# Macaron transformer block: two gated feed-forward halves around an attention mixer

A Trainium2 kernel in Tile, and a series of changes to it. Each change is traced through the code, then its result is given.

The kernel runs a feed-forward half, an attention mixer, a second feed-forward half and a final norm over 512 columns, with the activations kept in eight SBUF blocks `x[0]` to `x[7]`. A weight product is three `F32R` matmuls over high and low parts; ScalarE and VectorE split the weights into places of `w_all`. In `ffn`, the hidden blocks from `n1` on are taken in pairs, as the seven half-width products of `SEVEN` in four PSUM banks (the up blocks of the first pair apart). `pipeline` keeps loads, splits, products and follow-up steps in a heap ordered by time, rank and push count, and emits them in that order; TensorE always keeps it, and VectorE and ScalarE keep it inside `pipeline`. Tiles of one tag, such as "ptb" with two slots and "raw" with three, take over a slot once the old tile's last reader is done.

## The inputs

The reference program's inputs, by name, type and shape:

~~~text
x: float32 [1, 512, 1024]
ffn1_norm: float32 [1, 1024]
ffn1_w_gate: float32 [1, 1024, 2816]
ffn1_w_up: float32 [1, 1024, 2816]
ffn1_w_down: float32 [1, 2816, 1024]
mix_norm: float32 [1, 1024]
w_in: float32 [1, 1024, 3072]
lambda_q1: float32 [1, 64]
lambda_k1: float32 [1, 64]
lambda_q2: float32 [1, 64]
lambda_k2: float32 [1, 64]
subln_gain: float32 [1, 128]
w_out: float32 [1, 1024, 1024]
ffn2_norm: float32 [1, 1024]
ffn2_w_gate: float32 [1, 1024, 2816]
ffn2_w_up: float32 [1, 1024, 2816]
ffn2_w_down: float32 [1, 2816, 1024]
rel_bias: float32 [32, 16]
final_norm: float32 [1024]
~~~

## The kernel

This version passes the check below. Parts that the changes do not touch are left out, as marked.

~~~python
import heapq
import math
from contextlib import ExitStack
import numpy as np
import concourse.bacc as _bacc
import concourse.bass as bass
import concourse.tile as _tile
from concourse import mybir
from concourse._compat import with_exitstack
from concourse.bass_utils import run_bass_kernel_spmd as _run
from concourse.masks import make_identity
F32 = mybir.dt.float32
F32R = mybir.dt.float32r
I32 = mybir.dt.int32
AF = mybir.ActivationFunctionType
ALU = mybir.AluOpType
AX = mybir.AxisListType
P = 128
S = 512
D = 1024
FF = 2816
KD = D // P
JF = FF // P
HD = 64
NQ = S // P
EPS = 1e-6
LAM0 = 0.8 - 0.6 * math.exp(-0.3 * 0)
NB = 32
MAXD = 2048
RL = 640
BIG = 1.0e30
LAM_MAX = 1.0e30
WARM = 7
DIRECT = (0, 7)
EARLY = (5, 3)
PAIRED = (6, 4)
PLAIN = 6
SEVEN = (("a11", "w", "b11"), ("s3", "z", "t3"), ("s2", "x", "t2"), ("a12", "w", "b21"),
         ("s1", "y", "t1"), ("a22", "x", "t4"), ("s4", "y", "b22"))
LAST_SEVEN = SEVEN[:4] + (SEVEN[5], SEVEN[4], SEVEN[6])
PAIR_SLOTS = ((6, 7, 16, 17, 18, 19, 20), (28, 29, 30, 31, 32, 33, 21),
              (34, 35, 36, 37, 38, 39, 40), (41, 42, 12, 13, 43, 14, 15))
GROUP_SUMS = (((8, 9), (10, 11), (8, 9), (10, 11)), ((8, 9), (10, 11), (0, 1), (2, 3)))
STEP, PLAIN_STEP = 1410, 4080
HS = S // 2
ODD = 8
F32_MAX = 3.4028234e38
PSUM = bass.MemoryType.PSUM
DRAM = bass.MemoryType.DRAM
OFF = [0, 128, 384, 768]
@with_exitstack
def tile_macaron(ctx: ExitStack, tc, xs, xT, wf, wgu1, wst1, wd1, wdg1, wqk, wv, wo, wgu2, wst2, wd2,
                 wdg2, lams, relb, onehot, addc, out):
    nc = tc.nc
    V, A, G, T = nc.vector, nc.scalar, nc.gpsimd, nc.tensor
    ctx.enter_context(tc.manual_schedule(engines={mybir.EngineType.PE}))
    cp = ctx.enter_context(tc.tile_pool(name="cp", bufs=1))
    sl = ctx.enter_context(tc.tile_pool(name="sl", bufs=1))
    tp = ctx.enter_context(tc.tile_pool(name="tp", bufs=2))
    wp = ctx.enter_context(tc.tile_pool(name="wp", bufs=3))
    sp = ctx.enter_context(tc.tile_pool(name="sp", bufs=4))
    pp = ctx.enter_context(tc.tile_pool(name="pp", bufs=4, space=PSUM))
    dp = ctx.enter_context(tc.tile_pool(name="dp", bufs=1, space=DRAM))
    def slot(i, nm, dt=F32):
        return sl.tile([P, S], dt, tag=f"slot{i}", name=nm)
    def mm_bank(nm):
        return pp.tile([P, S], F32, tag="mm", name=nm, bufs=4)
    cp.tile([P, 96], F32, tag="pad", name="pad")
    xh = [cp.tile([P, S], F32R, tag=f"xh{k}", name=f"xh{k}") for k in range(KD)]
    xl = [cp.tile([P, S], F32R, tag=f"xl{k}", name=f"xl{k}") for k in range(KD)]
    sq = cp.tile([P, S], F32, tag="sq", name="sq")
    ones_m = cp.tile([P, P], F32, tag="ones", name="ones_m")
    ident = cp.tile([P, P], F32, tag="ident", name="ident")
    x = [None] + [cp.tile([P, S], F32, tag=f"x{k}", name=f"x{k}")[:] for k in range(1, KD)]
    x0 = sp.tile([P, S + 4 * KD + 1], F32, tag="x0", name="x0", bufs=1)
    sm = x0[:, S:]
    x[0] = x0[:, :S]
    w_all = wp.tile([P, 6 * 1024 + ODD], F32R, tag="w", name="w", bufs=1)
    w_used = [0]
    def w_place(shift=0):
        o = w_used[0] % 3 * 1024 + shift
        w_used[0] += 1
        return w_all[:, o:o + 1024], w_all[:, 3072 + o:4096 + o]
    def load_w(src, nm, n=1024, shift=0):
        raw = wp.tile([P, 1024], F32, tag="raw", name=f"raw_{nm}")
        nc.sync.dma_start(raw[:, :n], src)
        return (raw, *w_place(shift))
    def split_w(raw, h, l, a, b):
        A.copy(h[:, a:b], raw[:, a:b])
        V.tensor_tensor(l[:, a:b], raw[:, a:b], h[:, a:b].bitcast(F32), op=ALU.subtract)
    def get_w(src, nm, n=1024, shift=0):
        raw, h, l = load_w(src, nm, n, shift)
        split_w(raw, h, l, 0, n)
        return h, l
    def mm3(po, wh, wl, mh, ml, first, last, on=False):
        T.matmul(po, wh, mh, start=first, stop=False, skip_group_check=on)
        T.matmul(po, wh, ml, start=False, stop=False, skip_group_check=on)
        T.matmul(po, wl, mh, start=False, stop=last, skip_group_check=on)
    def gain(norm, k):
        return sm[:, norm * KD + k:norm * KD + k + 1]
    def split_x(k, norm, h, l, both=False):
        g = gain(norm, k)
        if both:
            A.activation(h[:, :256], x[k][:, :256], AF.Copy, scale=g)
            V.tensor_scalar_mul(h[:, 256:], x[k][:, 256:], g)
        else:
            A.activation(h[:], x[k], AF.Copy, scale=g)
        V.scalar_tensor_tensor(l[:], x[k], g, h[:].bitcast(F32), op0=ALU.mult, op1=ALU.subtract)
    def early_x(nm):
        return ([slot(28 + k, f"eh{nm}{k}", F32R) for k in range(KD)],
                [slot(36 + k, f"el{nm}{k}", F32R) for k in range(KD)])
    def square_x(k):
        if k == 0:
            A.activation(sq[:], x[k], AF.Square)
        else:
            t = tp.tile([P, S], F32, tag="ob", name=f"sqt{k}")
            A.activation(t[:], x[k], AF.Square)
            G.tensor_tensor(sq[:], sq[:], t[:], op=ALU.add)
    def rsqrt_steps(v, n, nm):
        yi = sp.tile([P, n], I32, tag=f"yi{n}", name=f"yi_{nm}")
        t = sp.tile([P, n], F32, tag=f"yt{n}", name=f"yt_{nm}")
        y = yi[:].bitcast(F32)
        def guess():
            V.tensor_single_scalar(yi[:], v.bitcast(I32), 1, op=ALU.logical_shift_right)
            V.tensor_scalar(yi[:], yi[:], -1.0, float(0x5F3759DF), op0=ALU.mult, op1=ALU.add)
        def newton():
            V.scalar_tensor_tensor(t[:], y, -0.5, y, op0=ALU.mult, op1=ALU.mult)
            V.tensor_tensor(t[:], t[:], v, op=ALU.mult)
            V.scalar_tensor_tensor(y, t[:], 1.5, y, op0=ALU.add, op1=ALU.mult)
        return y, [guess, newton, newton, newton]
    def rsqrt_small(v, n, nm):
        y, steps = rsqrt_steps(v, n, nm)
        for f in steps:
            f()
        return y
    def rstd(nm, res):
        def means():
            ps = pp.tile([P, S], F32, tag="s", name=f"st_{nm}", bufs=2)
            for i in range(NQ):
                T.matmul(ps[:, i:i + 1], sq[:, i * P:(i + 1) * P], ones_d[:, 0:1],
                         start=True, stop=True)
            v = sp.tile([P, NQ], F32, tag="nv", name=f"nv_{nm}")
            V.tensor_scalar_add(v[:], ps[:, :NQ], EPS)
            y = rsqrt_small(v[:], NQ, nm)
            col = res["col"] = sp.tile([P, NQ], F32, tag="rcol", name=f"rcol_{nm}")
            V.tensor_copy(col[:], y)
            dg = res["dg"] = tp.tile([P, S], F32, tag="ptb", name=f"dg_{nm}")
            for i in range(NQ):
                V.tensor_scalar_mul(dg[:, i * P:(i + 1) * P], ident[:], col[:, i:i + 1])
        def spread():
            pb = pp.tile([P, S], F32, tag="s", name=f"bc_{nm}", bufs=2)
            T.matmul(pb[:], ones_m[:], res["dg"][:], start=True, stop=True)
            bc = res["bc"] = cp.tile([P, S], F32, tag="rbc", name=f"rbc_{nm}")
            V.tensor_copy(bc[:], pb[:])
        return means, spread
    def ffn(wgu, wst, wd, wdg, n0, n1, norm, early, res, nm, hooks, ended, first=None,
# ... lines 157 to 160 left out
        def activated(j, t):
            h = ah[j] = slot(j, f"ah{nm}{j}", F32R)
            l = al[j] = slot(JF + j, f"al{nm}{j}", F32R)
            A.copy(h[:], t[:])
            V.tensor_tensor(l[:], t[:], h[:].bitcast(F32), op=ALU.subtract)
        def gate(j, pg, pu):
            t1 = tp.tile([P, S], F32, tag="ptb", name=f"t1{nm}{j}")
            if j < n0:
# ... lines 169 to 171 left out
                t2 = tp.tile([P, S], F32, tag="ob", name=f"t2{nm}{j}")
# ... lines 173 to 178 left out
        def normed_x(p):
            for k in (2 * p, 2 * p + 1):
                n = slot(8 + k, f"nx{nm}{k}")
                nx.append(n)
                V.scalar_tensor_tensor(n[:], x[k], gain(norm, k), res["bc"][:],
                                       op0=ALU.mult, op1=ALU.mult)
                A.copy(xh[k][:], n[:])
                V.tensor_tensor(xl[k][:], n[:], xh[k][:].bitcast(F32), op=ALU.subtract)
        def t_places():
            rows = [tp.tile([P, 5 * HS], F32R, tag=f"pr{p % 2}", name=f"tt{nm}{p}")
                    for p in range(4)]
            more = tp.tile([P, 12 * HS], F32R, tag="tx", name=f"tx{nm}", bufs=1)
            tl.extend(t[:, :4 * HS] for t in rows)
            th.extend(more[:, 4 * p * HS:4 * (p + 1) * HS] for p in range(3))
            th.append([t[:, 4 * HS:] for t in rows])
        def normed_t(p):
# ... lines 195 to 204 left out
            for i, t in enumerate((t0, t1)):
                c = slice(i * S, (i + 1) * S)
                if p < 3:
                    A.copy(th[p][:, c], t[:])
                    V.tensor_tensor(tl[p][:, c], t[:], th[p][:, c].bitcast(F32), op=ALU.subtract)
                else:
                    for q, u in enumerate((u0, u1)):
                        h = th[p][2 * i + q]
                        A.copy(h, t[:, u])
                        V.tensor_tensor(tl[p][:, i * S + q * HS:i * S + (q + 1) * HS], t[:, u],
                                        h.bitcast(F32), op=ALU.subtract)
        def up(j):
            wh, wl = up_w[j]
            pu = ups[j] = pp.tile([P, S], F32, tag="t", name=f"pu{nm}{j}", bufs=2)
            for k in range(KD):
                o = k // 2 * P + k % 2 * 4 * P
                o = slice(o, o + P)
                mm3(pu[:], wh[:, o], wl[:, o], xh[k][:], xl[k][:], k == 0, k == KD - 1)
                yield k
        def up_weights(j):
            up_w[j] = get_w(wst[j - n1][1], f"su{nm}{j}")
        ups, up_w = {}, {}
        left, right = slice(0, HS), slice(HS, S)
        units = [("g", n1)]
        for j in range(n1 + 2, PLAIN + 8, 2):
            units += [("g", j), ("u", j)]
        units += [("p", m) for m in range(5)] + [("d", 0, m) for m in range(0, KD, 2)]
        for j in range(PLAIN + 8, JF, 2):
            units += [("g", j), ("u", j)]
        units += [("p", m) for m in range(5, KD)] + [("d", 1, m) for m in range(0, KD, 2)]
        ops, begin, starts, now = [], {}, [], 0
        for u in units:
            begin[u] = len(ops)
            seven = LAST_SEVEN if last is not None and u == units[-1] else SEVEN
            for o in (("p",),) if u[0] == "p" else seven:
                ops.append((u, o))
# ... lines 241 to 243 left out
        def rows(u):
            if u[0] == "d":
                return wdg[u[1], u[2]], wdg[u[1], u[2] + 1]
            return [wst[u[1] + i - n1][int(u[0] == "u")] for i in range(2)]
        def sum_slots(u):
            if u[0] == "d":
                return GROUP_SUMS[u[1]][u[2] // 2]
            if u == units[0]:
                return PAIR_SLOTS[0][:2]
            if u[1] == PLAIN + 8:
                return GROUP_SUMS[0][u[0] == "u"]
            o = 2 if u[0] == "g" else 4
            return PAIR_SLOTS[(u[1] - PLAIN) // 2 % 4][o:o + 2]
        sums, raws, second, made, half, g, hs = {}, {}, {}, {}, [], {}, {}
        def weight_sums(u):
            r0, r1 = rows(u)
            a11, a21, a22 = r0[:, :512], r1[:, :512], r1[:, 512:]
            sums[u] = []
            for i, (a, b) in enumerate(((a21, a22), (a11, a21))):
                t = slot(sum_slots(u)[i], f"s{2 * i + 1}{nm}{'_'.join(map(str, u))}")
                nc.sync.dma_start(t[:], a)
                nc.gpsimd.dma_start(t[:], b, accum_op=ALU.add)
                sums[u].append(t)
        def load(u):
            raws[u] = []
            whole = [wd[u[1]]] if u[0] == "p" else [rows(u)[0], rows(u)[1][:, 512:]]
            for a in whole:
                t = wp.tile([P, 1024], F32, tag="raw", name=f"raw{len(raws[u])}{nm}{u[0]}")
                nc.sync.dma_start(t[:, :a.shape[-1]], a)
                raws[u].append(t)
        def source(t):
            u, o = ops[t]
            r0 = raws[u][0]
            if o[0] == "p":
                return r0[:, :PLAIN * P]
            return {"a11": r0[:, :512], "a12": r0[:, 512:], "a22": raws[u][-1][:, :512],
                    "s1": sums[u][0][:], "s3": sums[u][1][:], "s2": second.get(u),
                    "s4": second.get(u)}[o[0]]
        def total(t):
            u, o = ops[t]
            r0 = raws[u][0]
            if o[0] == "s2":
                s2 = second[u] = tp.tile([P, S], F32, tag="ob", name=f"s2{nm}{t}")[:]
                V.tensor_tensor(s2, sums[u][0][:], r0[:, :512], op=ALU.add)
            else:
                V.tensor_tensor(second[u], r0[:, 512:], second[u], op=ALU.add)
        def high(t):
            u, o = ops[t]
            if o[0] == "p":
                half.clear()
                h, l = w_place()
                made[t] = h[:, :PLAIN * P], l[:, :PLAIN * P]
            else:
                if not half:
                    h, l = w_place(ODD)
                    half.extend([(h[:, :512], l[:, :512]), (h[:, 512:], l[:, 512:])])
# ... lines 300 to 302 left out
            A.copy(made[t][0], source(t))
        def low(t):
            h, l = made[t]
            V.tensor_tensor(l, source(t), h.bitcast(F32), op=ALU.subtract)
        def moving(u, block):
            if u[0] == "d":
                return [hs[PLAIN + 8 * u[1] + 2 * p][block] for p in range(4)]
            if block[0] == "b":
                k, c = int(block[1]) - 1, (left, right)[int(block[2]) - 1]
                return [(xh[2 * p + k][:, c], xl[2 * p + k][:, c]) for p in range(4)]
            i = ("t1", "t3", "t4", "t2").index(block)
            c = slice(i * HS, (i + 1) * HS)
            return [(th[p][i] if p == 3 else th[p][:, c], tl[p][:, c]) for p in range(4)]
        events, count = [], [0]
        def at(time, rank, f, *a):
            count[0] += 1
            heapq.heappush(events, (time, rank, count[0], f, a))
        def put(time, f, *a):
            at(time, 0, f, *a)
        def run(until):
            while events and events[0][0] <= until:
                _, _, _, f, a = heapq.heappop(events)
                f(*a)
        def add(o, a, b):
            V.tensor_tensor(o, a, b, op=ALU.add)
        def mul(o, a, b):
            V.tensor_tensor(o, a, b, op=ALU.mult)
        def less(o, a, b):
            V.tensor_tensor(o, a, b, op=ALU.subtract)
        def stt(o, a, f, b, op1):
            V.scalar_tensor_tensor(o, a, f, b, op0=ALU.mult, op1=op1)
        def product(t):
            u, o = ops[t]
            h, l = made.pop(t)
            if o[0] == "p":
                m = u[1]
                po = mm_bank(f"pd{nm}{m}")
                for k in range(PLAIN):
                    c = slice(k * P, (k + 1) * P)
                    mm3(po[:], h[:, c], l[:, c], ah[k][:], al[k][:], k == 0, k == PLAIN - 1)
                put(starts[t + 1], stt, x[m], po[:], 0.5, x[m], ALU.add)
                return
            if t == begin[u]:
                made[u] = {}
                for b, tag in zip("wxyz", bank_tags(u)):
                    made[u][b] = pp.tile([P, S], F32, tag=tag, name=f"p{b}{u[0]}{nm}{t}",
                                         bufs=4 if tag == "mm" else 2)[:, :HS]
            banks = made[u]
            seeded = o[0] not in ("a11", "s3")
            for p, mv in enumerate(moving(u, o[2])):
                c = slice(p * P, (p + 1) * P)
                mm3(banks[o[1]], h[:, c], l[:, c], *mv, not seeded and p == 0, p == 3, seeded)
            if o[0] == "a11":
                put(starts[t + 1], A.copy, banks["x"], banks["w"])
            elif o[0] == "s2":
                put(starts[t + 1], A.copy, banks["y"], banks["x"])
            elif u[0] == "d":
                down_step(starts[t + 1], u, o[0], banks)
            else:
                pair_step(starts[t + 1], u, o[0], banks)
        def bank_tags(u):
            seq = [v for v in units if v[0] != "p"]
            n = seq.index(u)
            return ("mm",) * 4 if n == 0 or n % 2 else ("s", "t", "t", "s")
        def pair_step(t, u, o, banks):
            j = u[1]
            pw, px, py, pz = (banks[b] for b in "wxyz")
            p7 = (sq if u[0] == "u" else res["bc"])[:, left]
            if o == "s3":
                put(t, A.copy, p7, pz)
            elif u[0] == "g":
                if o == "a12":
                    def first_block():
                        g[j] = [tp.tile([P, S], F32, tag="ptb", name=f"g{r}{nm}{j}")
                                for r in range(2)]
                        A.activation(g[j][0][:, left], pw, AF.Silu)
                    put(t, first_block)
                    if j == n1:
                        put(t + STEP, lambda: mul(g[j][0][:, left], ups[j][:, left],
                                                  g[j][0][:, left]))
                    return
                if o == "s2":
                    return
                g0, g1 = g[j]
                if o == "s1":
                    put(t, add, g1[:, right], py, p7)
                elif o == "a22":
                    put(t, add, g1[:, left], px, p7)
                    put(t + STEP * (j > n1),
                        lambda: A.activation(g1[:], g1[:], AF.Silu, scale=-1.0))
                elif o == "s4":
                    put(t, A.activation, g0[:, right], py, AF.Silu)
                    if j == n1:
                        put(t, mul, g1[:], ups[j + 1][:], g1[:])
                        put(t + STEP, mul, g0[:, right], ups[j][:, right], g0[:, right])
                        kept(j, t, t - 2 * STEP, t + STEP)
            else:
                g0, g1 = g[j]
                if o == "a12":
                    put(t, mul, g0[:, left], pw, g0[:, left])
                elif o == "s1":
                    put(t, add, sq[:, right], py, p7)
                elif o == "a22":
                    put(t, add, sq[:, left], px, p7)
                    put(t, stt, g1[:], sq[:], -1.0, g1[:], ALU.mult)
                elif o == "s4":
                    put(t, mul, g0[:, right], py, g0[:, right])
                    kept(j, t - STEP, t - 3 * STEP, t)
        def kept(j, t1, t0, t2):
            g0, g1 = g[j]
            def cast(o, a):
                A.copy(o, a)
            def rest(o, a, h):
                V.tensor_tensor(o, a, h.bitcast(F32), op=ALU.subtract)
            def parts(t, h, l, a):
                put(t, cast, h, a)
                put(t + STEP, rest, l, a, h)
            if j < PLAIN:
                for r, t in ((1, t1), (0, t2)):
                    h = ah[j + r] = slot(j + r, f"ah{nm}{j + r}", F32R)
                    l = al[j + r] = slot(JF + j + r, f"al{nm}{j + r}", F32R)
                    parts(t + STEP, h[:], l[:], g[j][r][:])
                return
            places = [lambda n=n, i=i: slot(i, f"h{n}{nm}{j}", F32R)
                      for n, i in enumerate(PAIR_SLOTS[(j - PLAIN) // 2 % 4])]
            t = {}
            def b11():
                t["b"] = places[0]()
                A.copy(t["b"][:, left], g0[:, left])
            def b2():
                t["h2"] = places[1]()
                A.copy(t["h2"][:], g1[:])
            def b2_rest():
                t["l2"] = places[2]()
                rest(t["l2"][:], g1[:], t["h2"][:])
            def t0_parts():
                t["h0"] = places[3]()
                A.copy(t["h0"][:], g0[:])
            def t0_rest():
                t["l0"] = places[4]()
                rest(t["l0"][:], g0[:], t["h0"][:])
            def t1_parts():
                t["h1"] = places[5]()
                A.copy(t["h1"][:], g1[:])
            def t1_rest():
                t["l1"] = places[6]()
                rest(t["l1"][:], g1[:], t["h1"][:])
                b = hs[j] = {"b11": (t["b"][:, left], t["b"][:, right])}
                for n, i, c in (("b21", 2, left), ("b22", 2, right), ("t1", 0, left),
                                ("t3", 0, right), ("t4", 1, left), ("t2", 1, right)):
                    b[n] = t[f"h{i}"][:, c], t[f"l{i}"][:, c]
            put(t0 + STEP, b11)
            put(t0 + 2 * STEP, lambda: rest(t["b"][:, right], g0[:, left], t["b"][:, left]))
            put(t1 + STEP, b2)
            n = max(t1, t2) + STEP
            put(n, b2_rest)
            put(n, less, g0[:, left], g0[:, left], g0[:, right])
            put(n, less, g0[:, right], g1[:, right], g0[:, right])
            put(n + STEP, t0_parts)
            put(n + STEP, stt, g1[:, right], g1[:, right], -1.0, g0[:, left], ALU.subtract)
            put(n + STEP, stt, g1[:, left], g1[:, right], -1.0, g1[:, left], ALU.subtract)
            put(n + STEP, t1_parts)
            put(n + 2 * STEP, t0_rest)
            put(n + 2 * STEP, t1_rest)
        def down_step(t, u, o, banks):
            _, group, m = u
            pw, px, py, pz = (banks[b] for b in "wxyz")
            p7 = res["bc"][:, left]
            x0_, x1_ = x[m], x[m + 1]
            if o == "s3":
                put(t, A.copy, p7, pz)
                for c in (left, right):
                    put(t + STEP, stt, x1_[:, c], p7, -0.5, x1_[:, c], ALU.add)
            elif o == "a12":
                put(t, stt, x0_[:, left], pw, 0.5, x0_[:, left], ALU.add)
            elif o == "s1":
                put(t, stt, x1_[:, right], py, -0.5, x1_[:, right], ALU.add)
            elif o == "a22":
                put(t, stt, x1_[:, left], px, -0.5, x1_[:, left], ALU.add)
            else:
                put(t, stt, x0_[:, right], py, 0.5, x0_[:, right], ALU.add)
            if last is not None and u == units[-1]:
                last(t, o, put)
            elif group == 1 and o in ("a22", "s4"):
                ended(m + (o == "a22"), t, put)
        def pipeline():
            seen = {}
            for t, (u, o) in enumerate(ops):
                if o[0] == "p":
                    at(starts[t] - 2 * PLAIN_STEP, 1, load, u)
                    at(starts[t] - 2 * STEP, 3, high, t)
                    at(starts[t] - STEP, 2.5, low, t)
                else:
                    if t == begin[u]:
                        if u != units[0]:
                            time, s0 = starts[t] - 14 * STEP, sum_slots(u)
                            if s0 in seen:
                                time = max(time, starts[begin[seen[s0]] + 2])
                            seen[s0] = u
                            at(time, 1, weight_sums, u)
                        at(starts[t] - 7 * STEP, 1.5, load, u)
                    if o[0] in ("s2", "s4"):
                        at(starts[t] - 5 * STEP, 2, total, t)
                    at(starts[t] - 4 * STEP, 3, high, t)
                    at(starts[t] - 3 * STEP, 2.5, low, t)
                at(starts[t], 4, product, t)
            if bias is not None:
                at(starts[begin["p", 5]], 5, bias[0])
                at(starts[begin["d", 1, 0] + 2], 5, bias[1])
            up_weights(n1 + 1)
            for i in range(2):
                for k in up(n1 + i):
                    prepared(n1 + i, k)
                    run((8 * i + k - 15) * 680)
            run(1 << 40)
        j0 = 0
        if first is not None:
            j0 = 2
            due += first
# ... lines 522 to 524 left out
        def prepared(j, k):
            if (j, k) in prepare:
                f, p = prepare[j, k]
                f(p)
        order = ExitStack()
        for j in range(j0, n1):
# ... lines 531 to 534 left out
            if j == 2 and first is not None:
                pg, pu = [pp.tile([P, S], F32, tag="t", name=f"p{c}{nm}2", bufs=2) for c in "gu"]
# ... lines 537 to 539 left out
            for hf in range(2):
                wh, wl = get_w(wgu[j, hf], f"gu{nm}{j}_{hf}")
                for kk in range(4):
# ... lines 543 to 547 left out
                    if (j, k) in hooks:
                        hooks[j, k]()
                        while due and "bc" in res:
                            gate(*due.pop(0))
                    if (j, k) == (n1 - 1, 5):
                        up_weights(n1)
                    prepared(j, k)
                    if (j, k) == (n0, 0):
                        weight_sums(units[0])
            due.append((j, pg, pu))
            while due and "bc" in res:
                gate(*due.pop(0))
        with order, tc.manual_schedule(engines={mybir.EngineType.DVE, mybir.EngineType.Activation}):
            pipeline()
    G.memset(ones_m[:], 1.0)
    ones_d = sp.tile([P, 1], F32, tag="onesd", name="ones_d", bufs=1)
    G.memset(ones_d[:], 1.0 / D)
    one = sp.tile([P, 1], F32, tag="one", name="one", bufs=1)
    A.copy(one[:], ones_d[:])
    warm = pp.tile([P, S], F32, tag="s", name="warm", bufs=2)
# ... lines 568 to 572 left out
    def add_square(k):
        V.tensor_tensor(sq[:], sq[:], sqts[k][:], op=ALU.add)
    with tc.manual_schedule(engines={mybir.EngineType.DVE, mybir.EngineType.Activation}):
        for t in range(4):
            raw = wp.tile([P, 1024], F32, tag="raw", name=f"raw_f{t}")
# ... lines 578 to 605 left out
    dt_ = dp.tile([16, RL], F32, name="bias_rows")
    bias_in = []
    def bias_load():
        oh = tp.tile([P, 1280], F32, tag="pr0", name="oh")[:NB, :RL]
        nc.gpsimd.dma_start(oh, onehot)
        rb = sp.tile([NB, 16], F32, tag="rb", name="rb", bufs=1)
        nc.gpsimd.dma_start(rb[:], relb)
        ac = tp.tile([P, 1280], F32, tag="pr1", name="ac")[:16, :RL]
        nc.gpsimd.dma_start(ac, addc)
        bias_in.extend([oh, rb, ac])
    def bias_rows():
        oh, rb, ac = bias_in
        bv = tp.tile([P, 1280], F32, tag="pr0", name="bv")[:16, :RL]
        for c0 in (0, 320):
            pb = pp.tile([P, S], F32, tag="s", name=f"pbias{c0}", bufs=2)
            T.matmul(pb[:16, :320], rb[:], oh[:, c0:c0 + 320], start=True, stop=True)
            V.tensor_tensor(bv[:, c0:c0 + 320], ac[:, c0:c0 + 320], pb[:16, :320],
                            op=ALU.subtract)
        nc.gpsimd.dma_start(dt_[:], bv)
    def strip(h, i):
        b = slot(8 + i, f"strip{h}")
        ap = dt_[h:h + 1, :]
        nc.sync.dma_start(b[:], bass.AP(tensor=ap.tensor, offset=ap.offset,
                                        ap=[[1, P], [1, S]]))
        return b
    n1 = {}
    means, spread = rstd("n1", n1)
    means()
    def squared(m, t, put):
        if m == 1:
            put(t + STEP, A.activation, sq[:], x[m], AF.Square)
            return
        sqt = {}
        def square():
            sqt[0] = tp.tile([P, S], F32, tag="ptb", name=f"sqd{m}")
            A.activation(sqt[0][:], x[m], AF.Square)
        put(t + STEP, square)
        put(t + 2 * STEP, lambda: V.tensor_tensor(sq[:], sq[:], sqt[0][:], op=ALU.add))
    def to_mixer(m, t, put):
        g = gain(1, m)
        put(t + STEP, lambda: A.activation(xh[m][:], x[m], AF.Copy, scale=g))
        squared(m, t, put)
        put(t + 2 * STEP, lambda: V.scalar_tensor_tensor(xl[m][:], x[m], g, xh[m][:].bitcast(F32),
                                                  op0=ALU.mult, op1=ALU.subtract))
    ffn(wgu1, wst1, wd1, wdg1, EARLY[0], PAIRED[0], 0, early, n1, "a", {(2, 2): spread}, to_mixer,
        firsts, (bias_load, bias_rows))
    lt = tp.tile([P, S], F32, tag="ob", name="lt")[:, :4 * HD].rearrange("p (a d) -> p a d", a=4)
    nc.gpsimd.dma_start(lt.rearrange("p a d -> p (a d)"), lams.to_broadcast([P, 4 * HD]))
    lp = tp.tile([P, S], F32, tag="ob", name="lp")[:, :2 * HD].rearrange("p (a d) -> p a d", a=2)
    V.tensor_tensor(lp, lt[:, 0:2, :], lt[:, 2:4, :], op=ALU.mult)
    ls = sp.tile([P, 2], F32, tag="lme", name="ls", bufs=1)
    V.reduce_sum(ls[:], lp, axis=AX.X)
    A.activation(ls[:], ls[:], AF.Exp)
    nlam = sp.tile([P, 1], F32, tag="nlam", name="nlam", bufs=1)
    V.tensor_tensor(nlam[:], ls[:, 1:2], ls[:, 0:1], op=ALU.subtract)
    V.tensor_scalar_add(nlam[:], nlam[:], -LAM0)
    keep = sp.tile([P, 1], F32, tag="keep", name="keep", bufs=1)
    V.tensor_tensor(keep[:], nlam[:], nlam[:], op=ALU.subtract)
    V.tensor_scalar(nlam[:], nlam[:], LAM_MAX, -LAM_MAX, op0=ALU.min, op1=ALU.max)
    V.tensor_tensor(nlam[:], nlam[:], keep[:], op=ALU.add)
    kap = sp.tile([P, 1], F32, tag="kap", name="kap", bufs=1)
    V.tensor_scalar_mul(kap[:], nlam[:], -1.0)
    V.tensor_tensor(kap[:], kap[:], nlam[:], op=ALU.max)
    V.tensor_scalar_max(kap[:], kap[:], 1.0)
    V.reciprocal(kap[:], kap[:])
    kap_eps = sp.tile([P, 1], F32, tag="kape", name="kap_eps", bufs=1)
    V.tensor_scalar(kap_eps[:], kap[:], EPS, kap[:], op0=ALU.mult, op1=ALU.mult)
    kap_top = sp.tile([P, 1], F32, tag="kapt", name="kap_top", bufs=1)
    V.tensor_scalar(kap_top[:], kap[:], F32_MAX, kap[:], op0=ALU.mult, op1=ALU.mult)
    sub8 = sp.tile([P, 1], F32, tag="sub8", name="sub8", bufs=1)
    V.tensor_scalar_mul(sub8[:], sm[:, 4 * KD:4 * KD + 1], 1.0 - LAM0)
    plan = ["q0", "v0", "q1", "v1", "q2", "q3", "q4", "v2", "q5", "q6", "v3", "q7"]
    v_end = [8 * plan.index(f"v{u // 2}") + 8 for u in range(8)]
    at = {}
    def put(t, rank, f, *a):
        at.setdefault(t, []).append((rank, f, a))
    units, chunks = [], []
    held = {}
    def unit(src, nm):
        units.append((src, nm))
        return len(units) - 1
    loaded, ready, later = {}, {}, []
    def load(n):
        if n < len(units) and n not in loaded:
            loaded[n] = load_w(*units[n])
            ready[n] = loaded[n][1:]
    def high(n, c):
        raw, h, l = loaded[n]
        A.copy(h[:, c:c + 512], raw[:, c:c + 512])
    def low(n, c):
        raw, h, l = loaded[n]
        V.tensor_tensor(l[:, c:c + 512], raw[:, c:c + 512], h[:, c:c + 512].bitcast(F32),
                        op=ALU.subtract)
    def prep(n, now=False):
        if n >= len(units):
            return
        load(n)
        for c in (0, 512):
            if now:
                split_w(*loaded[n], c, c + 512)
            else:
                later.append((lambda c=c: high(n, c), lambda c=c: low(n, c)))
    def ahead(n):
        prep(n + 2)
        load(n + 3)
        return ready[n]
    vt = {}
    def v_chunks(qr):
# ... lines 714 to 716 left out
        def chunk(c):
# ... lines 718 to 723 left out
            wh, wl = ready[us[kh]]
            xs = slice(i * P, (i + 1) * P)
            for k in range(4 * kh, 4 * kh + 4):
                o = (k % 4) * 256
# ... lines 728 to 730 left out
            if kh == 1:
                if hf == 0:
                    vt[vi, i] = slot(vi * 4 + i, f"v{vi}{i}")
                A.activation(vt[vi, i][:, hf * 256:hf * 256 + 256], po, AF.Copy,
                             scale=held["col"][:, i:i + 1])
            if c == 7:
                ahead(us[1])
        return [lambda c=c: chunk(c) for c in range(2 * NQ)]
    qk = {}
    lo, hi = slice(0, 64), slice(64, 128)
    def qk_chunks(u):
        us = [unit(wqk[u, hf], f"qk{u}{hf}") for hf in range(2)]
# ... lines 743 to 752 left out
        def tiles():
            b0 = 31 + (u % 2) * 6
            qk[u] = [slot(b0 + i, f"{n}{u}", F32R)
                     for i, n in enumerate(("q0", "q1", "k0", "k1", "l0", "l1"))]
            return qk[u]
        def scaled():
            tq = st["tq"] = slot(28, f"tq{u}")
            tk = st["tk"] = slot(30, f"tk{u}")
            V.scalar_tensor_tensor(tq[:], st["pq"][:], -(HD ** -0.5), held["bc"][:],
                                   op0=ALU.mult, op1=ALU.mult)
            V.tensor_tensor(tk[:], st["pk"][:], held["bc"][:], op=ALU.mult)
            return tq, tk
        def evac_q():
            q0, q1, k0, k1, l0, l1 = tiles()
            tq, tk = scaled()
            A.copy(k0[lo, :], tk[lo, :])
            A.copy(k1[hi, :], tk[hi, :])
            A.copy(q0[lo, :], tq[lo, :])
            A.copy(q1[hi, :], tq[hi, :])
        def evac_k():
            q0, q1, k0, k1, l0, l1 = qk[u]
            tq, tk = st["tq"], st["tk"]
            def other_half(t, a, b):
                nc.sync.dma_start(t[b, :].bitcast(F32), t[a, :].bitcast(F32))
            other_half(k0, lo, hi)
            other_half(k1, hi, lo)
            for a, b, kx, lx in ((lo, hi, k0, l0), (hi, lo, k1, l1)):
                V.tensor_tensor(lx[a, :], tk[a, :], kx[a, :].bitcast(F32), op=ALU.subtract)
                other_half(lx, a, b)
            for a, b, qx in ((lo, hi, q0), (hi, lo, q1)):
                V.tensor_tensor(qx[b, :], tq[a, :], qx[a, :].bitcast(F32), op=ALU.subtract)
        def evac_now():
            q0, q1, k0, k1, l0, l1 = tiles()
            tq, tk = scaled()
            for a, b, qx, kx, lx in ((lo, hi, q0, k0, l0), (hi, lo, q1, k1, l1)):
                A.copy(qx[a, :], tq[a, :])
                V.tensor_tensor(qx[b, :], tq[a, :], qx[a, :].bitcast(F32), op=ALU.subtract)
                A.copy(kx[a, :], tk[a, :])
                A.copy(kx[b, :], tk[a, :])
                V.tensor_tensor(lx[a, :], tk[a, :], kx[a, :].bitcast(F32), op=ALU.subtract)
                A.copy(lx[b, :], lx[a, :].bitcast(F32))
        e = 8 * plan.index(f"q{u}") + 7
        if u in DIRECT:
            put(e, 11, evac_now)
        else:
            put(e, 11, evac_q)
            put(e + 1, 11, evac_k)
        return [lambda k=k: chunk(k) for k in range(KD)]
    mh, ml = [None] * KD, [None] * KD
    def attention(u, s):
        diff = u < 4
        st = {}
        def begin():
            st["b"] = [strip(2 * u + m, (u % 2) * 2 + m) for m in range(2)]
            st["pr"] = [tp.tile([P, 1280], F32, tag=f"pr{m}", name=f"pr{u}{m}") for m in range(2)]
            for n in ("mx", "ls", "rl"):
                st[n] = sp.tile([P, 2, NQ], F32, tag=n, name=f"{n}{u}")
            for n in ("cc", "cs", "ss"):
                st[n] = sp.tile([P, NQ], F32, tag=n, name=f"{n}{u}")
        def score(m, i):
# ... lines 813 to 816 left out
            ps = pp.tile([P, S], F32, tag="s", name=f"sc{u}{m}{i}", bufs=2)
# ... lines 818 to 836 left out
        def turn(m, i):
            w = (i + 1) * P
            pt = pp.tile([P, S], F32, tag="t", name=f"pt{u}{m}{i}", bufs=2)
            for k in range(i + 1):
                T.transpose(pt[:, k * P:(k + 1) * P],
                            st["pr"][m][:, OFF[i] + k * P:OFF[i] + (k + 1) * P], ident[:])
            ptb = tp.tile([P, S], F32, tag="ptb", name=f"ptb{u}{m}{i}", bufs=2)
            A.copy(ptb[:, :w], pt[:, :w])
            st["ptb", m, i] = ptb
# ... lines 846 to 854 left out
        def squares():
            ob_ = tp.tile([P, S], F32, tag="ob", name=f"ob{u}")
            ob = st["ob"] = ob_[:].rearrange("p (i d) -> p i d", i=NQ)
            if diff:
                V.tensor_scalar_mul(st["cs"][:], st["rl"][:, 0, :], kap[:])
                for i in range(NQ):
                    A.activation(ob[:, i, :], st["po3"][:, i, :], AF.Square,
                                 scale=st["cs"][:, i:i + 1], accum_out=st["ss"][:, i:i + 1])
        def mean():
            f = st["f"] = sp.tile([P, NQ, 1], F32, tag="f", name=f"f{u}")
            f2 = st["f2"] = f[:].rearrange("p i o -> p (i o)")
            ss = st["ss"]
            V.scalar_tensor_tensor(f2, ss[:], kap_top[:], st["cs"][:], op0=ALU.is_le, op1=ALU.mult)
            V.tensor_scalar(ss[:], ss[:], 1.0 / P, kap_eps[:], op0=ALU.mult, op1=ALU.add)
            st["y"], st["rs"] = rsqrt_steps(ss[:], NQ, f"a{u}")
        def scale(a=0, b=NQ):
            po3, ob = st["po3"][:, a:b], st["ob"][:, a:b]
            if diff:
# ... lines 873 to 880 left out
        def finish():
            ot = pp.tile([P, S], F32, tag="t", name=f"ot{u}", bufs=2)
# ... lines 883 to 891 left out
        def finish_low():
            h, l, ot = mh[u], ml[u], st["ot"]
            if diff:
                V.scalar_tensor_tensor(l[:], ot[:], sub8[:], h[:].bitcast(F32),
                                       op0=ALU.mult, op1=ALU.subtract)
            else:
                V.tensor_tensor(l[:], ot[:], h[:].bitcast(F32), op=ALU.subtract)
# ... lines 899 to 931 left out
    WO = 3
    wo_units = [unit(wo[m], f"wo{m}") for m in range(KD)]
    wo_ps = {}
    def wo_mm(m, ks):
        wh, wl = ready[wo_units[m]]
        for k in ks:
            o = k * P
            mm3(wo_ps[m][:], wh[:, o:o + P], wl[:, o:o + P], mh[k][:], ml[k][:],
                k == 0, k == KD - 1)
    def wo_chunk(m, c):
        if c == 0:
            if m + 2 < WO:
                prep(wo_units[m] + 2)
            wo_ps[m] = mm_bank(f"pwo{m}")
        wo_mm(m, range(2 * c, 2 * c + 2))
# ... lines 947 to 979 left out
    def wo_end(m):
        V.tensor_tensor(x[m], wo_ps[m][:], x[m], op=ALU.add)
        split_x(m, 2, early[0][m], early[1][m])
        square_x(m)
# ... lines 984 to 995 left out
    eps = sp.tile([P, 1], F32, tag="eps", name="eps", bufs=1)
    G.memset(eps[:], EPS)
    root = sp.tile([P, 1], F32, tag="root", name="root", bufs=1)
# ... lines 999 to 1014 left out
    def final_means(hh):
        ps = pp.tile([P, S], F32, tag="mm", name=f"st_n4{hh}", bufs=4)
# ... lines 1017 to 1021 left out
        y = sp.tile([P, n], F32, tag="ly", name=f"ly{hh}")
        t = sp.tile([P, n], F32, tag="lt", name=f"lt{hh}")
# ... lines 1024 to 1028 left out
        dg = fin["dg", hh] = tp.tile([P, S], F32, tag="ptb", name=f"dgl{hh}")
        for i in range(n):
            V.tensor_scalar_mul(dg[:, i * P:(i + 1) * P], ident[:], y[:, i:i + 1])
    def final_spread(hh):
        pb = fin["pb", hh] = pp.tile([P, S], F32, tag="mm", name=f"bcl{hh}", bufs=4)
        T.matmul(pb[:, :HS], ones_m[:], fin["dg", hh][:, :HS], start=True, stop=True)
    def final_out(hh, pairs):
        c = slice(hh * HS, (hh + 1) * HS)
        pb = fin["pb", hh]
        for g2 in pairs:
            y = cp.tile([P, S], F32, tag=f"xh{hh * 4 + g2}", name=f"y{hh}{g2}")
# ... lines 1040 to 1049 left out
    def final_end():
        final_spread(0)
        final_out(0, range(1))
        final_means(1)
        final_out(0, range(1, 4))
        final_spread(1)
        final_out(1, range(4))
# ... lines 1057 to 1060 left out
_INS = ["xs", "xT", "wf", "wgu1", "wst1", "wd1", "wdg1", "wqk", "wv", "wo", "wgu2", "wst2", "wd2", "wdg2",
        "lams", "relb", "onehot", "addc"]
_OUT_SHAPE = [D, S]
def _bucket(n):
    n = np.maximum(n, 0)
    ex = NB // 2
    nf = np.maximum(n, 1).astype(np.float32)
    large = ex + (np.log(nf / np.float32(ex)) / np.float32(math.log(MAXD / ex))
                  * np.float32(NB - ex)).astype(np.int32)
    large = np.minimum(large, NB - 1)
    return np.where(n < ex, n, large)
# ... lines 1072 to 1081 left out
def kernel(x, ffn1_norm, ffn1_w_gate, ffn1_w_up, ffn1_w_down, mix_norm, w_in,
# ... lines 1083 to 1085 left out
    def pair_tiles(l, r):
        n = l.shape[1] // P
        t = np.stack([a(l).reshape(2, 4, P, n, P), a(r).reshape(2, 4, P, n, P)], axis=0)
        return np.ascontiguousarray(t.transpose(4, 1, 3, 2, 0, 5)).reshape(n, 2, P, 1024)
    def col_tiles(w):
        k = w.shape[0] // P
        n = w.shape[1] // P
        return np.ascontiguousarray(a(w).reshape(k, P, n, P).transpose(2, 1, 0, 3)).reshape(n, P, k * P)
    def block_tiles(g, u, n):
        t = np.stack([col_tiles(w)[n:].reshape(JF - n, P, KD, P) for w in (g, u)], axis=1)
        t = np.concatenate([t[:, :, :, 0::2], t[:, :, :, 1::2]], axis=3)
        return np.ascontiguousarray(t).reshape(JF - n, 2, P, KD * P)
    def group_tiles(w):
        t = w[:, :, PLAIN * P:].reshape(KD, P, 2, 4, 2, P)
        return np.ascontiguousarray(t.transpose(2, 0, 1, 4, 3, 5)).reshape(2, KD, P, 8 * P)
# ... lines 1101 to 1136 left out
    args = [nc.dram_tensor(n + "_dram", arrays[n].shape, mybir.dt.from_np(arrays[n].dtype),
                           kind="ExternalInput").ap() for n in _INS]
    args.append(nc.dram_tensor("out_0_dram", _OUT_SHAPE, F32, kind="ExternalOutput").ap())
# ... lines 1140 to 1144 left out
~~~

## The check

Each version is built for the chip and then run in the instruction-level simulator with its race detector on. The run must end, and the outputs must be finite and agree with the reference within bounds. A version can fail by a data race (a PSUM bank conflict among them), a semaphore race, a deadlock, NaN or inf, wrong values, a read of memory that it has not written, or a refusal by the build. The simulator fills memory that was never written with NaN and refuses most reads of bytes that still belong to an earlier tile. Tile gives a tile its slot at its first write; tiles of one tag take their slots in the order in which the code first writes them, while other ready work may be reordered; a deadlock over slots is found when the kernel is built.

## Change 1, to the kernel above

~~~diff
--- before.py
+++ after.py
@@ -368,6 +368,12 @@
             j = u[1]
             pw, px, py, pz = (banks[b] for b in "wxyz")
             p7 = (sq if u[0] == "u" else res["bc"])[:, left]
+            def silu(r, c, p, scale=1.0):
+                if r not in g.setdefault(j, {}):
+                    g[j][r] = tp.tile([P, S], F32, tag="ptb", name=f"g{r}{nm}{j}")
+                A.activation(g[j][r][:, c], p, AF.Silu, scale=scale)
+            def times_up(r, c):
+                mul(g[j][r][:, c], ups[j + r][:, c], g[j][r][:, c])
             if o == "s3":
                 put(t, A.copy, p7, pz)
             elif u[0] == "g":
@@ -409,7 +415,7 @@
                     put(t, mul, g0[:, right], py, g0[:, right])
                     kept(j, t - STEP, t - 3 * STEP, t)
         def kept(j, t1, t0, t2):
-            g0, g1 = g[j]
+            g0, g1 = g[j][0], g[j][1]
             def cast(o, a):
                 A.copy(o, a)
             def rest(o, a, h):
@@ -454,16 +460,17 @@
             put(t0 + STEP, b11)
             put(t0 + 2 * STEP, lambda: rest(t["b"][:, right], g0[:, left], t["b"][:, left]))
             put(t1 + STEP, b2)
-            n = max(t1, t2) + STEP
-            put(n, b2_rest)
+            n = max(t1, t2)
             put(n, less, g0[:, left], g0[:, left], g0[:, right])
-            put(n, less, g0[:, right], g1[:, right], g0[:, right])
-            put(n + STEP, t0_parts)
-            put(n + STEP, stt, g1[:, right], g1[:, right], -1.0, g0[:, left], ALU.subtract)
-            put(n + STEP, stt, g1[:, left], g1[:, right], -1.0, g1[:, left], ALU.subtract)
-            put(n + STEP, t1_parts)
-            put(n + 2 * STEP, t0_rest)
-            put(n + 2 * STEP, t1_rest)
+            put(n + STEP, b2_rest)
+            put(n + STEP, less, g0[:, right], g1[:, right], g0[:, right])
+            put(n + 2 * STEP, t0_parts)
+            put(n + 2 * STEP, stt, g1[:, right], g1[:, right], -1.0, g0[:, left], ALU.subtract)
+            put(n + 2 * STEP, stt, g1[:, left], g1[:, right], -1.0, g1[:, left], ALU.subtract)
+            at(n + 3 * STEP, 5, t1_parts)
+            late = 2 * STEP * (j > n1)
+            at(n + 3 * STEP + late, 1, t0_rest)
+            at(n + 4 * STEP + late, 1, t1_rest)
         def down_step(t, u, o, banks):
             _, group, m = u
             pw, px, py, pz = (banks[b] for b in "wxyz")
@@ -490,8 +497,8 @@
             for t, (u, o) in enumerate(ops):
                 if o[0] == "p":
                     at(starts[t] - 2 * PLAIN_STEP, 1, load, u)
-                    at(starts[t] - 2 * STEP, 3, high, t)
-                    at(starts[t] - STEP, 2.5, low, t)
+                    at(starts[t] - 3 * STEP, 3, high, t)
+                    at(starts[t] - 2 * STEP, 2.5, low, t)
                 else:
                     if t == begin[u]:
                         if u != units[0]:
@@ -499,6 +506,8 @@
                             if s0 in seen:
                                 time = max(time, starts[begin[seen[s0]] + 2])
                             seen[s0] = u
+                            if u == ("g", PLAIN + 10):
+                                time += STEP
                             at(time, 1, weight_sums, u)
                         at(starts[t] - 7 * STEP, 1.5, load, u)
                     if o[0] in ("s2", "s4"):
~~~

In `kept` the first subtraction moves one `STEP` earlier and later parts move later, "p" ops are split one `STEP` earlier, one `weight_sums` is delayed, and two uncalled helpers appear. Two things are to be checked: whether `t0_rest` and `t1_rest` read their "ptb" tiles before the next pair's first writes need those slots, and whether the `w_all` columns written for "p" ops have no product still to come.

In the first `ffn`, `n1` is 6. Counted in `STEP`s from op 0, `kept` is called from "s4", op 6, with `t2` = 8, so `n` = 8. `late` is 0, so `t0_rest` stands at 11 and `t1_rest` at 12, both rank 1. The next pair starts at op 7: its "a12", op 10, puts `first_block` at 11, and its "s1", op 11, puts `add` into `g1[:, right]` at 12 with rank 0, ahead of `t1_rest`.

Both run on VectorE under `manual_schedule`; the Trainium skill, "TensorE: Matmul & The Clock Gate", calls DVE strict FIFO. "ptb" has two slots. `t0_rest` frees one, and the new `g0` takes it. The old `g1` holds the other until `t1_rest` reads it. The `add` waits for that slot and `t1_rest` waits behind the `add`, so the circle closes. Later `low` and `total` calls, which would free "raw" tiles, stand behind the same `add`.

`w_place` rotates three places and two block ops share one. A first "p" op's place was last handed to op `t - 4` or an earlier one, whose product precedes `high`.

Verdict: it deadlocks.

Result: the version deadlocked.

~~~text
DeadlockException: Deadlock detected!
Tile raw1ag_1081 (needed by I-1082, InstDMACopy from kernel.py::272) is waiting for a slot of tag 'raw' of pool 'wp' (bufs=3); all of that tag's slots are held by raw0ag_1079, raw0au_937, raw1au_939.
Tile g1a8_1017 (needed by I-1039, InstTensorTensor from kernel.py::327) is waiting for a slot of tag 'ptb' of pool 'tp' (bufs=2); all of that tag's slots are held by g0a8_1016, g1a6_876.
If the tiles on a line above must be live at the same time, raise bufs= for their tag or give some of them another tag.
  line 1149, in kernel: with _tile.TileContext(nc) as tc:
~~~

## Change 2, to the kernel above

This one passes the check and is taken as given; a later change starts from it.

~~~diff
--- before.py
+++ after.py
@@ -490,8 +490,8 @@
             for t, (u, o) in enumerate(ops):
                 if o[0] == "p":
                     at(starts[t] - 2 * PLAIN_STEP, 1, load, u)
-                    at(starts[t] - 2 * STEP, 3, high, t)
-                    at(starts[t] - STEP, 2.5, low, t)
+                    at(starts[t] - 3 * STEP, 3, high, t)
+                    at(starts[t] - 2 * STEP, 2.5, low, t)
                 else:
                     if t == begin[u]:
                         if u != units[0]:
~~~

## Change 3, to the kernel above

~~~diff
--- before.py
+++ after.py
@@ -632,7 +632,7 @@
     means, spread = rstd("n1", n1)
     means()
     def squared(m, t, put):
-        if m == 1:
+        if m == 0:
             put(t + STEP, A.activation, sq[:], x[m], AF.Square)
             return
         sqt = {}
~~~

In `squared`, the block whose square is written straight into `sq`, rather than added to it, becomes block 0 instead of block 1. Two things are to be checked: whether block 0 is the first that `ended` passes on in `down_step`, so that `sq` ends with all eight squares, and whether `pair_step` has finished with `sq` as `p7` before the first square touches it.

`down_step` calls `ended(m + (o == "a22"), t, put)` for "a22" and "s4", and `SEVEN` lists "a22" ahead of "s4". The blocks are therefore passed on as 1, 0, 3, 2, 5, 4, 7, 6. With `t` the time given for block 1, its square now goes to a "ptb" tile at `t + STEP` and is added to `sq` at `t + 2 * STEP`. Block 0 comes one op later with `t + STEP`, so its `A.activation, sq[:], x[m], AF.Square` also falls at `t + 2 * STEP`.

Time and rank tie, so the push count decides: the add was pushed first and is emitted first. The activation then overwrites all of `sq`. The square of block 1 is gone and six more are added, so `sq` ends with seven of eight.

`pair_step` last uses `sq` in the "u" unit of `j` = 20. Three "p" ops and most of a "d" unit lie between that and the first square, so it has finished. Its leftover sums are wiped together with block 1. `means` reduces `sq`, so the norm comes out with too small a sum.

Verdict: it gives wrong values.

Result: the version gave wrong values.

~~~text
output 0 (1, 512, 1024): relative error 1.377e-01 (under 2e-2 is asked for); farthest at (0, 44, 660): -1.8966827392578125 for -0.5345319509506226
~~~

## Change 4, on top of change 2

~~~diff
--- before.py
+++ after.py
@@ -368,36 +368,34 @@
             j = u[1]
             pw, px, py, pz = (banks[b] for b in "wxyz")
             p7 = (sq if u[0] == "u" else res["bc"])[:, left]
+            def silu(r, c, p, scale=1.0):
+                if r not in g.setdefault(j, {}):
+                    g[j][r] = tp.tile([P, S], F32, tag="ptb", name=f"g{r}{nm}{j}")
+                A.activation(g[j][r][:, c], p, AF.Silu, scale=scale)
+            def times_up(r, c):
+                mul(g[j][r][:, c], ups[j + r][:, c], g[j][r][:, c])
             if o == "s3":
                 put(t, A.copy, p7, pz)
             elif u[0] == "g":
                 if o == "a12":
-                    def first_block():
-                        g[j] = [tp.tile([P, S], F32, tag="ptb", name=f"g{r}{nm}{j}")
-                                for r in range(2)]
-                        A.activation(g[j][0][:, left], pw, AF.Silu)
-                    put(t, first_block)
                     if j == n1:
-                        put(t + STEP, lambda: mul(g[j][0][:, left], ups[j][:, left],
-                                                  g[j][0][:, left]))
-                    return
-                if o == "s2":
-                    return
-                g0, g1 = g[j]
-                if o == "s1":
-                    put(t, add, g1[:, right], py, p7)
+                        put(t, silu, 0, left, pw)
+                        put(t + STEP, times_up, 0, left)
+                    else:
+                        at(t + STEP, 2, silu, 0, left, pw)
+                elif o == "s1":
+                    put(t, add, res["bc"][:, right], py, p7)
                 elif o == "a22":
-                    put(t, add, g1[:, left], px, p7)
-                    put(t + STEP * (j > n1),
-                        lambda: A.activation(g1[:], g1[:], AF.Silu, scale=-1.0))
+                    put(t, add, p7, px, p7)
+                    put(t + STEP * (j > n1), silu, 1, slice(0, S), res["bc"][:], -1.0)
                 elif o == "s4":
-                    put(t, A.activation, g0[:, right], py, AF.Silu)
+                    put(t, silu, 0, right, py)
                     if j == n1:
-                        put(t, mul, g1[:], ups[j + 1][:], g1[:])
-                        put(t + STEP, mul, g0[:, right], ups[j][:, right], g0[:, right])
+                        put(t, times_up, 1, slice(0, S))
+                        put(t + STEP, times_up, 0, right)
                         kept(j, t, t - 2 * STEP, t + STEP)
             else:
-                g0, g1 = g[j]
+                g0, g1 = g[j][0], g[j][1]
                 if o == "a12":
                     put(t, mul, g0[:, left], pw, g0[:, left])
                 elif o == "s1":
@@ -409,7 +407,7 @@
                     put(t, mul, g0[:, right], py, g0[:, right])
                     kept(j, t - STEP, t - 3 * STEP, t)
         def kept(j, t1, t0, t2):
-            g0, g1 = g[j]
+            g0, g1 = g[j][0], g[j][1]
             def cast(o, a):
                 A.copy(o, a)
             def rest(o, a, h):
@@ -454,16 +452,17 @@
             put(t0 + STEP, b11)
             put(t0 + 2 * STEP, lambda: rest(t["b"][:, right], g0[:, left], t["b"][:, left]))
             put(t1 + STEP, b2)
-            n = max(t1, t2) + STEP
-            put(n, b2_rest)
+            n = max(t1, t2)
             put(n, less, g0[:, left], g0[:, left], g0[:, right])
-            put(n, less, g0[:, right], g1[:, right], g0[:, right])
-            put(n + STEP, t0_parts)
-            put(n + STEP, stt, g1[:, right], g1[:, right], -1.0, g0[:, left], ALU.subtract)
-            put(n + STEP, stt, g1[:, left], g1[:, right], -1.0, g1[:, left], ALU.subtract)
-            put(n + STEP, t1_parts)
-            put(n + 2 * STEP, t0_rest)
-            put(n + 2 * STEP, t1_rest)
+            put(n + STEP, b2_rest)
+            put(n + STEP, less, g0[:, right], g1[:, right], g0[:, right])
+            put(n + 2 * STEP, t0_parts)
+            put(n + 2 * STEP, stt, g1[:, right], g1[:, right], -1.0, g0[:, left], ALU.subtract)
+            put(n + 2 * STEP, stt, g1[:, left], g1[:, right], -1.0, g1[:, left], ALU.subtract)
+            at(n + 3 * STEP, 5, t1_parts)
+            late = 2 * STEP * (j > n1)
+            at(n + 3 * STEP + late, 1, t0_rest)
+            at(n + 4 * STEP + late, 1, t1_rest)
         def down_step(t, u, o, banks):
             _, group, m = u
             pw, px, py, pz = (banks[b] for b in "wxyz")
@@ -499,6 +498,8 @@
                             if s0 in seen:
                                 time = max(time, starts[begin[seen[s0]] + 2])
                             seen[s0] = u
+                            if u == ("g", PLAIN + 10):
+                                time += STEP
                             at(time, 1, weight_sums, u)
                         at(starts[t] - 7 * STEP, 1.5, load, u)
                     if o[0] in ("s2", "s4"):
~~~

The gate sums move from `g1` into `res["bc"]`, `silu` creates each "ptb" tile at its first use, and `kept` and one `weight_sums` are retimed. Two things are to be checked: whether `t0_rest` and `t1_rest` are issued before `silu` first writes the next pair's "ptb" tiles, and whether both halves of `res["bc"]` are free when written and stay intact until `silu` reads them.

For `j == n1 == 6`, counted in `STEP`s from op 0, `kept` has `n` = 8, so `t0_rest` is at 11 and `t1_rest` at 12, both rank 1. The next unit starts at op 7; its "a12", op 10, queues `silu` for `g0` at 12, rank 2, and its "a22", op 12, queues `silu` for `g1` at 14. "s1" touches no "ptb" tile. For a later pair whose "u" unit ends at `t`, `late` puts the rests at `t` + 5 and `t` + 6, rank 1, while the next pair's `silu` calls come at `t` + 5, rank 2, and `t` + 7. Each slot's last reader is emitted ahead of its new writer.

The `up` loop, with its `prepared` calls, ends when `run` has reached time 0; the first write to the right half of `res["bc"]` is at 5. In a "g" unit "s3" fills the left half, "s1" reads it into the right half, and "a22" then updates the left. `silu` reads both after that add. "u" units use `sq`, so the next writer is the "s3" of a later "g" or "d" unit, after that read.

Verdict: it passes the check.

Result: the version passed the check.

## Change 5, on top of change 4

~~~diff
--- before.py
+++ after.py
@@ -489,8 +489,8 @@
             for t, (u, o) in enumerate(ops):
                 if o[0] == "p":
                     at(starts[t] - 2 * PLAIN_STEP, 1, load, u)
-                    at(starts[t] - 3 * STEP, 3, high, t)
-                    at(starts[t] - 2 * STEP, 2.5, low, t)
+                    at(starts[t] - 2 * STEP, 3, high, t)
+                    at(starts[t] - STEP, 2.5, low, t)
                 else:
                     if t == begin[u]:
                         if u != units[0]:
~~~

For "p" ops, `high` and `low` are each queued one `STEP` later, at two and one `STEP`s before the product. Two things are to be checked: whether each "raw" tile is read by `low` before a later `load` needs its slot, and whether the `w_all` columns written for a "p" op are complete before its `product` and needed by no earlier op still to be issued.

Each "p" op has one "raw" tile and the tag has three slots, so the load for "p" op `m + 3` needs the tile of `m`. That load is queued 2 * 4080 before its product, which is the start of product `m + 1`; `low` of `m` stands 1410 before product `m`. The "d" unit behind a run loads 9870 ahead, and its second tile needs the slot of the second last "p" op, whose `low` is 9570 ahead. That DMA simply waits on the sync queue. The `low` reads a tile loaded long before, and the new tiles' first reader, `high`, is queued 5640 ahead, so neither VectorE nor ScalarE is stuck in front of the `low`.

`high` at two `STEP`s and `low` at one both precede `product`, rank 4 at `starts[t]`, so all 768 columns of both parts are written. A later write falls behind some earlier products and ahead of none, so no earlier op loses columns it still had. `w_place` is called in the same order: the last "p" `high` is 6900 before the "d" unit, whose own first `high` is 5640 before it.

Verdict: it passes the check.

Result: the version passed the check.

## Change 6, to the kernel above

~~~diff
--- before.py
+++ after.py
@@ -461,9 +461,9 @@
             put(n + STEP, t0_parts)
             put(n + STEP, stt, g1[:, right], g1[:, right], -1.0, g0[:, left], ALU.subtract)
             put(n + STEP, stt, g1[:, left], g1[:, right], -1.0, g1[:, left], ALU.subtract)
-            put(n + STEP, t1_parts)
             put(n + 2 * STEP, t0_rest)
-            put(n + 2 * STEP, t1_rest)
+            put(n + 2 * STEP, t1_parts)
+            put(n + 3 * STEP, t1_rest)
         def down_step(t, u, o, banks):
             _, group, m = u
             pw, px, py, pz = (banks[b] for b in "wxyz")
~~~

In `kept`, `t1_parts` and `t1_rest` are each queued one `STEP` later, with `t0_rest` now ahead of `t1_parts`. Two things are to be checked: whether the last reads of `g0` and `g1` are issued before the next pair's first writes to its "ptb" tiles, and whether `t1_rest` fills `hs[j]` before `moving` looks it up.

Counted in `STEP`s from op 0, `kept` for `j == n1 == 6` has `t2` = 8 and `n` = 9, so `t0_rest` and `t1_parts` are at 11 and `t1_rest` at 12. The next unit starts at op 7: "a12", op 10, puts `first_block` at 11, and "s1", op 11, puts `add` into `g1[:, right]` at 12. All have rank 0, so the push count decides, and `kept` pushed during product 6. VectorE gets `t0_rest`, `t1_rest`, `add`; ScalarE gets `t1_parts`, `first_block`. Each old "ptb" tile has its last read ahead of the write that needs its slot, and of ScalarE's work `t1_rest` needs `t1_parts`, which is ahead of `first_block`. For a later pair whose "u" unit ends at `t`, the rests are at `t` + 3 and `t` + 4, `first_block` at `t` + 4 and `add` at `t` + 5, with the tie settled the same way.

`moving` reads `hs` only in "d" units. `t1_rest` comes four `STEP`s, 5640, after a "u" unit. Between `j` = 12 and group 0 stand five "p" ops, 20400; between `j` = 20 and group 1 stand three, 12240. `hs[j]` is filled in time.

Verdict: it passes the check.

Result: the version passed the check.

## Change 7, on top of change 6

~~~diff
--- before.py
+++ after.py
@@ -372,30 +372,20 @@
                 put(t, A.copy, p7, pz)
             elif u[0] == "g":
                 if o == "a12":
-                    def first_block():
-                        g[j] = [tp.tile([P, S], F32, tag="ptb", name=f"g{r}{nm}{j}")
-                                for r in range(2)]
-                        A.activation(g[j][0][:, left], pw, AF.Silu)
-                    put(t, first_block)
-                    if j == n1:
-                        put(t + STEP, lambda: mul(g[j][0][:, left], ups[j][:, left],
-                                                  g[j][0][:, left]))
-                    return
-                if o == "s2":
-                    return
+                    g[j] = [tp.tile([P, S], F32, tag="ptb", name=f"g{r}{nm}{j}") for r in range(2)]
+                    put(t, A.activation, g[j][0][:, left], pw, AF.Silu)
                 g0, g1 = g[j]
                 if o == "s1":
                     put(t, add, g1[:, right], py, p7)
                 elif o == "a22":
                     put(t, add, g1[:, left], px, p7)
-                    put(t + STEP * (j > n1),
-                        lambda: A.activation(g1[:], g1[:], AF.Silu, scale=-1.0))
+                    put(t + STEP, lambda: A.activation(g1[:], g1[:], AF.Silu, scale=-1.0))
                 elif o == "s4":
                     put(t, A.activation, g0[:, right], py, AF.Silu)
                     if j == n1:
-                        put(t, mul, g1[:], ups[j + 1][:], g1[:])
-                        put(t + STEP, mul, g0[:, right], ups[j][:, right], g0[:, right])
-                        kept(j, t, t - 2 * STEP, t + STEP)
+                        for r in (1, 0):
+                            put(t + (2 - r) * STEP, mul, g[j][r][:], ups[j + r][:], g[j][r][:])
+                        kept(j, t + STEP, t + 2 * STEP, t + 2 * STEP)
             else:
                 g0, g1 = g[j]
                 if o == "a12":
@@ -632,7 +622,7 @@
     means, spread = rstd("n1", n1)
     means()
     def squared(m, t, put):
-        if m == 1:
+        if m == 0:
             put(t + STEP, A.activation, sq[:], x[m], AF.Square)
             return
         sqt = {}
~~~

The "ptb" tiles are now created when "a12" is issued, the `n1` pair's up multiplies cover whole tiles at later times with `kept` shifted to match, and `squared` starts from block 0. Two things are to be checked: whether the `n1` pair's `t0_rest` and `t1_rest` precede the next pair's first "ptb" writes in engine order, and whether `sq` ends with every block's square.

"s4" of the pair `j == n1 == 6` is op 6, so `t` is 7 in `STEP`s and `kept` gets 8, 9, 9; `n` is 10. `t0_rest` falls at 12 and `t1_rest` at 13. The next unit starts at op 7: its Silu into `g0` is at 11, and "s1", op 11, puts `add` into `g1[:, right]` at 12. VectorE's order is `t0_rest`, `add`, `t1_rest`, and the Trainium skill, "TensorE: Matmul & The Clock Gate", calls DVE strict FIFO.

"ptb" has two slots. After `t0_rest` the new `g0` takes one; the old `g1` keeps the other until `t1_rest` reads it. The `add` needs that slot and `t1_rest` is queued behind the `add`. Nothing can move, and the `low` calls that would free "raw" tiles are stuck there too.

`sq` is also wrong: `down_step` passes on block 1 before block 0, so block 0's direct write wipes block 1's square. The `rest` of "b11", at 11, further reads `g0[:, left]` after `less` replaced it at 10. Both would show only in values; the circle is found when the kernel is built, hence first.

Verdict: it deadlocks.

Result: the version deadlocked.

~~~text
DeadlockException: Deadlock detected!
Tile raw1ag_1080 (needed by I-1081, InstDMACopy from kernel.py::272) is waiting for a slot of tag 'raw' of pool 'wp' (bufs=3); all of that tag's slots are held by raw0ag_1078, raw0au_932, raw1au_934.
Tile g1a8_1011 (needed by I-1038, InstTensorTensor from kernel.py::327) is waiting for a slot of tag 'ptb' of pool 'tp' (bufs=2); all of that tag's slots are held by g0a8_1010, g1a6_876.
If the tiles on a line above must be live at the same time, raise bufs= for their tag or give some of them another tag.
  line 1130, in kernel: with _tile.TileContext(nc) as tc:
~~~
